# A change to a kernel

A Trainium2 kernel in Tile. Each change is traced through the code before it is run; then its result is given, and at the end why.

## The reference

~~~python
import math
import jax, jax.numpy as jnp
from jax import lax
import numpy as np
D_MODEL = 2048
BATCH = 1
SEQ = 256
DEPTH = 1
CHUNK = 64
N_MIXERS = 2
EPS = 1e-6
GLA_HEADS = 4
GLA_KEY_WIDTH = D_MODEL // 2
GLA_VAL_WIDTH = D_MODEL
GLA_DK = GLA_KEY_WIDTH // GLA_HEADS
GLA_DV = GLA_VAL_WIDTH // GLA_HEADS
GLA_GATE_RANK = 16
GLA_GATE_TEMP = 16.0
GLA_IN_WIDTH = 2 * GLA_KEY_WIDTH + 2 * GLA_VAL_WIDTH + GLA_GATE_RANK
S5_WIDTH = D_MODEL // 2
S5_GROUP = 16
S5_GROUPS = S5_WIDTH // S5_GROUP
S5_STATE = 64
S5_DT_MIN = 1e-3
S5_DT_MAX = 1e-1
S5_EIG_CLIP = -1e-4
MLP_HIDDEN = 4 * D_MODEL
kernel_name = "hybrid_gla_s5_stream_block"
def _rmsnorm(x, g):
    xf = x.astype(jnp.float32)
    y = xf * lax.rsqrt(jnp.mean(xf * xf, axis=-1, keepdims=True) + EPS)
    return (y * g.astype(jnp.float32)).astype(x.dtype)
def _gla_mixer(h, w_in, w_gate_up, b_gate, o_norm, w_out):
    bsz, seq, _ = h.shape
    nc = seq // CHUNK
    proj = h @ w_in
    q, k, v, r, g_low = jnp.split(
        proj,
        [GLA_KEY_WIDTH, 2 * GLA_KEY_WIDTH, 2 * GLA_KEY_WIDTH + GLA_VAL_WIDTH,
         2 * GLA_KEY_WIDTH + 2 * GLA_VAL_WIDTH], axis=-1)
    log_a = jax.nn.log_sigmoid((g_low @ w_gate_up + b_gate).astype(jnp.float32)) / GLA_GATE_TEMP
    def to_chunks(t, dh):
        return t.reshape(bsz, nc, CHUNK, GLA_HEADS, dh).transpose(1, 0, 3, 2, 4).astype(jnp.float32)
    qc = to_chunks(q, GLA_DK) * (GLA_DK ** -0.5)
    kc = to_chunks(k, GLA_DK)
    vc = to_chunks(v, GLA_DV)
    ac = to_chunks(log_a, GLA_DK)
    cum = jnp.cumsum(ac, axis=3)
    total = cum[:, :, :, -1:, :]
    k_dec = kc * jnp.exp(total - cum)
    chunk_decay = jnp.exp(total[:, :, :, 0, :])
    def step(state, xs):
        q_c, k_c, v_c, d_c = xs
        state = d_c[..., None] * state + jnp.einsum('bhck,bhcv->bhkv', k_c, v_c)
        return state, jnp.einsum('bhck,bhkv->bhcv', q_c, state)
    s0 = jnp.zeros((bsz, GLA_HEADS, GLA_DK, GLA_DV), jnp.float32)
    _, o = lax.scan(step, s0, (qc, k_dec, vc, chunk_decay))
    o = o * lax.rsqrt(jnp.mean(o * o, axis=-1, keepdims=True) + EPS) * o_norm.astype(jnp.float32)
    o = o.transpose(1, 0, 3, 2, 4).reshape(bsz, seq, GLA_VAL_WIDTH).astype(h.dtype)
    return (o * jax.nn.silu(r)) @ w_out
def _s5_mixer(h, w_in, lam_re, lam_im, log_dt, b_re, b_im, c_re, c_im, d_skip, w_out):
    bsz, seq, _ = h.shape
    u = (h @ w_in).astype(jnp.float32)
    ug = u.reshape(bsz, seq, S5_GROUPS, S5_GROUP)
    lr = jnp.minimum(lam_re.astype(jnp.float32), S5_EIG_CLIP)
    li = lam_im.astype(jnp.float32)
    dt = jnp.exp(log_dt.astype(jnp.float32))[:, None]
    mag = jnp.exp(lr * dt)
    ang = li * dt
    ab_re = mag * jnp.cos(ang)
    ab_im = mag * jnp.sin(ang)
    den = lr * lr + li * li
    nr = ab_re - 1.0
    f_re = (nr * lr + ab_im * li) / den
    f_im = (ab_im * lr - nr * li) / den
    br = b_re.astype(jnp.float32)
    bi = b_im.astype(jnp.float32)
    bb_re = f_re[..., None] * br - f_im[..., None] * bi
    bb_im = f_re[..., None] * bi + f_im[..., None] * br
    bu_re = jnp.einsum('gnc,blgc->blgn', bb_re, ug)
    bu_im = jnp.einsum('gnc,blgc->blgn', bb_im, ug)
    a_re = jnp.broadcast_to(ab_re, bu_re.shape)
    a_im = jnp.broadcast_to(ab_im, bu_im.shape)
    def combine(e1, e2):
        a1r, a1i, b1r, b1i = e1
        a2r, a2i, b2r, b2i = e2
        return (a2r * a1r - a2i * a1i,
                a2r * a1i + a2i * a1r,
                a2r * b1r - a2i * b1i + b2r,
                a2r * b1i + a2i * b1r + b2i)
    _, _, x_re, x_im = lax.associative_scan(combine, (a_re, a_im, bu_re, bu_im), axis=1)
    y = (jnp.einsum('gcn,blgn->blgc', c_re.astype(jnp.float32), x_re)
         - jnp.einsum('gcn,blgn->blgc', c_im.astype(jnp.float32), x_im))
    y = y.reshape(bsz, seq, S5_WIDTH) + d_skip.astype(jnp.float32) * u
    y = jax.nn.gelu(y).astype(h.dtype)
    val, gate = jnp.split(y @ w_out, 2, axis=-1)
    return val * jax.nn.sigmoid(gate)
def _sq_relu_mlp(h, w_up, w_down):
    a = jax.nn.relu(h @ w_up)
    return (a * a) @ w_down
def setup_inputs(seed: int = 0) -> dict:
    key = jax.random.key(seed)
    ks = jax.random.split(key, 24)
    n_gla = len(range(0, DEPTH, N_MIXERS))
    n_s5 = len(range(1, DEPTH, N_MIXERS))
    res_scale = (2 * DEPTH) ** -0.5
    def nrm(k, shape, scale):
        return jax.random.normal(k, shape, jnp.float32) * scale
    def gain(k, shape):
        return 1.0 + 0.02 * jax.random.normal(k, shape, jnp.float32)
    lam_im0 = math.pi * jnp.arange(S5_STATE, dtype=jnp.float32)
    return {
        'x': jax.random.normal(ks[0], (BATCH, SEQ, D_MODEL), jnp.float32),
        'gla_norm': gain(ks[1], (n_gla, D_MODEL)),
        'gla_w_in': nrm(ks[2], (n_gla, D_MODEL, GLA_IN_WIDTH), D_MODEL ** -0.5),
        'gla_w_gate_up': nrm(ks[3], (n_gla, GLA_GATE_RANK, GLA_KEY_WIDTH), GLA_GATE_RANK ** -0.5),
        'gla_b_gate': 1.0 + 0.1 * jax.random.normal(ks[4], (n_gla, GLA_KEY_WIDTH), jnp.float32),
        'gla_o_norm': gain(ks[5], (n_gla, GLA_DV)),
        'gla_w_out': nrm(ks[6], (n_gla, GLA_VAL_WIDTH, D_MODEL), GLA_VAL_WIDTH ** -0.5 * res_scale),
        's5_norm': gain(ks[7], (n_s5, D_MODEL)),
        's5_w_in': nrm(ks[8], (n_s5, D_MODEL, S5_WIDTH), D_MODEL ** -0.5),
        's5_lam_re': -0.5 + 0.01 * jax.random.normal(ks[9], (n_s5, S5_GROUPS, S5_STATE), jnp.float32),
        's5_lam_im': lam_im0 + 0.01 * jax.random.normal(ks[10], (n_s5, S5_GROUPS, S5_STATE), jnp.float32),
        's5_log_dt': jax.random.uniform(ks[11], (n_s5, S5_GROUPS), jnp.float32,
                                        minval=math.log(S5_DT_MIN), maxval=math.log(S5_DT_MAX)),
        's5_b_re': nrm(ks[12], (n_s5, S5_GROUPS, S5_STATE, S5_GROUP), (2 * S5_GROUP) ** -0.5),
        's5_b_im': nrm(ks[13], (n_s5, S5_GROUPS, S5_STATE, S5_GROUP), (2 * S5_GROUP) ** -0.5),
        's5_c_re': nrm(ks[14], (n_s5, S5_GROUPS, S5_GROUP, S5_STATE), (2 * S5_STATE) ** -0.5),
        's5_c_im': nrm(ks[15], (n_s5, S5_GROUPS, S5_GROUP, S5_STATE), (2 * S5_STATE) ** -0.5),
        's5_d': jax.random.normal(ks[16], (n_s5, S5_WIDTH), jnp.float32),
        's5_w_out': nrm(ks[17], (n_s5, S5_WIDTH, 2 * D_MODEL), S5_WIDTH ** -0.5 * res_scale),
        'mlp_norm': gain(ks[18], (DEPTH, D_MODEL)),
        'mlp_w_up': nrm(ks[19], (DEPTH, D_MODEL, MLP_HIDDEN), D_MODEL ** -0.5),
        'mlp_w_down': nrm(ks[20], (DEPTH, MLP_HIDDEN, D_MODEL), MLP_HIDDEN ** -0.5 * res_scale),
        'final_norm': gain(ks[21], (D_MODEL,)),
    }
def reference(x, gla_norm, gla_w_in, gla_w_gate_up, gla_b_gate, gla_o_norm, gla_w_out,
              s5_norm, s5_w_in, s5_lam_re, s5_lam_im, s5_log_dt, s5_b_re, s5_b_im,
              s5_c_re, s5_c_im, s5_d, s5_w_out, mlp_norm, mlp_w_up, mlp_w_down, final_norm):
    h = x
    for i in range(DEPTH):
        j = i // N_MIXERS
        if i % N_MIXERS == 0:
            h = h + _gla_mixer(_rmsnorm(h, gla_norm[j]), gla_w_in[j], gla_w_gate_up[j],
                               gla_b_gate[j], gla_o_norm[j], gla_w_out[j])
        else:
            h = h + _s5_mixer(_rmsnorm(h, s5_norm[j]), s5_w_in[j], s5_lam_re[j], s5_lam_im[j],
                              s5_log_dt[j], s5_b_re[j], s5_b_im[j], s5_c_re[j], s5_c_im[j],
                              s5_d[j], s5_w_out[j])
        h = h + _sq_relu_mlp(_rmsnorm(h, mlp_norm[i]), mlp_w_up[i], mlp_w_down[i])
    return _rmsnorm(h, final_norm)
_drawn_inputs = setup_inputs
def setup_inputs(seed=0):
    import zlib
    import numpy as np
    out = dict(_drawn_inputs(seed))
    spreads = {}
    factors = {'gla_norm': 3.213,
     'gla_b_gate': 2.736,
     'gla_o_norm': 6.637,
     'mlp_norm': 12.239,
     'final_norm': 7.629}
    for name, (base, spread) in spreads.items():
        noise = np.random.default_rng([zlib.crc32(name.encode()), seed]).standard_normal(out[name].shape)
        drawn = base * np.exp(spread * noise) if base else spread * noise
        out[name] = __import__('jax').numpy.asarray(drawn.astype(out[name].dtype))
    for name, factor in factors.items():
        out[name] = (out[name] * factor).astype(out[name].dtype)
    return out
~~~

## The kernel

This version passes the check below. Parts that the changes do not touch are left out, as marked.

~~~python
from collections import deque
from contextlib import ExitStack, contextmanager
import concourse.bass as bass
import concourse.tile as tile
from concourse import mybir
from concourse._compat import with_exitstack
from concourse.masks import make_identity
F32 = mybir.dt.float32
F32R = mybir.dt.float32r
AF = mybir.ActivationFunctionType
ALU = mybir.AluOpType
P = 128
T = 256
NT = T // P
D = 2048
KT = D // P
HEADS = 4
# ... lines 18 to 21 left out
CHUNK = 64
GATE_TEMP = 16.0
HID = 8192
EPS = 1e-6
G = 1024
GT = 512
WMAX = G + RANK
SLOT = 1088
WRAP = 16
ROW = 320
CUT = 12
OFF = 48
EVEN = (5, 6)
MR = 2 * GT
ROUNDS = HID // MR
WARM = 8
FINE = 3
@with_exitstack
def tile_gla_mlp(ctx, tc, x, xt, cols, w_vg, w_in, w_gate, w_out, w_up, w_down, final_norm, out):
    nc = tc.nc
    const = ctx.enter_context(tc.tile_pool(name="const", bufs=1))
    big = ctx.enter_context(tc.tile_pool(name="big", bufs=2))
    mid = ctx.enter_context(tc.tile_pool(name="mid", bufs=1))
    wpool = ctx.enter_context(tc.tile_pool(name="wpool", bufs=5))
# ... lines 46 to 51 stand in the diff
    def acc_banks(n):
        acc_free.rotate(-n)
        return [psum_bank(acc_free[k - n]) for k in range(n)]
# ... lines 55 to 66 stand in the diff
    last_mm, newest, ordered = [None], [None], [False]
    last_load, last_hi, last_lo, last_sum, last_end = [None], [None], [None], [None], [None]
    def copy_hi(to, raw):
        with ExitStack() as order:
            if last_end[0]:
                order.enter_context(tc.issue_after(last_end[0]))
            if ordered[0]:
                order.enter_context(tc.issue_after(last_hi[0].ins))
            last_hi[0] = nc.scalar.copy(to, raw)
    def slots():
        return [wpool.tile([P, SLOT], F32R, tag=i, name=i) for i in ("hi", "lo")]
    def parts(raw, n, to, pieces=None):
        hi, lo = to
        for s in (slice(*p) for p in pieces or [(0, n)]):
            copy_hi(hi[:, s], raw[:, s])
            with ExitStack() as order:
                if last_sum[0]:
                    order.enter_context(tc.issue_after(last_sum[0]))
                last_lo[0] = nc.vector.tensor_tensor(lo[:, s], raw[:, s], hi[:, s].bitcast(F32), op=ALU.subtract)
        return hi, lo
    n_raw = [None]
    def raw_tile():
        if n_raw[0] is not None:
            n_raw[0] += 1
            if n_raw[0] % 7 == 0:
                return wpool.tile([P, G], F32, tag="more", name="raw", bufs=1)
        return wpool.tile([P, WMAX], F32, tag="raw", name="raw", bufs=6)
    def weights(src, n, pieces=None, room=None, gap=None):
        to = room or slots()
        raw = raw_tile()
        loads, pieces = pieces or ([(0, n)], [(0, n)])
        for s in (slice(*p) for p in loads):
            dst = raw[:, s]
            if len(src.shape) == 3:
                dst = dst.rearrange("p (i c) -> p i c", i=2)
                with ExitStack() as order:
                    if n_raw[0] == 7:
                        order.enter_context(tc.issue_after(last_load[0].ins))
                    last_load[0] = nc.sync.dma_start(out=dst, in_=src)
                between = SLOT - OFF - 2 * GT if gap else 0
                to = [a[:, OFF - between : OFF + 2 * GT + between].rearrange("p (i c) -> p i c", i=2)[:, :, between:] for a in to]
                copy_hi(to[0], dst)
                with ExitStack() as order:
                    if last_sum[0]:
                        order.enter_context(tc.issue_after(last_sum[0]))
                    last_lo[0] = nc.vector.tensor_tensor(to[1], dst, to[0].bitcast(F32), op=ALU.subtract)
                return to
            else:
                last_load[0] = (nc.sync if last_load[0] else nc.scalar).dma_start(out=dst, in_=src[:, s])
        return parts(raw, n, to, pieces)
    def halves(o, x, w, first, last):
        n = w.shape[-1]
        for c in range(0, n, T) if n % T == 0 else (0,):
            m = slice(c, c + T) if n % T == 0 else slice(0, n)
            nc.tensor.matmul(o[:, m], x, w[:, m], start=first and c == 0, stop=last, skip_group_check=True)
# ... lines 122 to 144 left out
    def pair_of(w, kp, c0, even):
        return weights(w[2 * kp * P : 2 * (kp + 1) * P, c0 : c0 + GT].rearrange("(i p) c -> p i c", p=P), 2 * GT, gap=kp in even)
    def turned(row, w, c0, even=(0,), acc=None):
        acc = acc or acc_banks(GT // P // 2)
        for kp in range(KT // 2):
            wh, wl = pair_of(w, kp, c0, even)
            for i in range(2):
                kt = 2 * kp + i
                ah, al = row(kt)
                for j in range(GT // P):
                    s = slice(j * P, (j + 1) * P)
                    o = acc[j // 2][:, j % 2 * T : (j % 2 + 1) * T]
                    for n, (u, m) in enumerate(((wh, ah), (wh, al), (wl, ah))):
                        nc.tensor.matmul(
                            o, u[:, i, s], m, start=kt == 0 and n == 0 and j % 2 == 0,
                            stop=kt == KT - 1 and n == 2, skip_group_check=True,
                        )
# ... lines 162 to 167 stand in the diff
        order.insert(a, EVEN[0])
        order.insert(b, EVEN[1])
        return order
    def rows(w, c0, n=G, r0=0):
        return lambda kt: w[r0 + kt * P : r0 + (kt + 1) * P, c0 : c0 + n]
    colt = const.tile([P, 44], F32, name="colt")
    nc.scalar.dma_start(out=colt, in_=cols)
    g1 = lambda kt: colt[:, kt : kt + 1]
    g2 = lambda kt: colt[:, KT + kt : KT + kt + 1]
    go = lambda i: colt[:, 2 * KT + i : 2 * KT + i + 1]
# ... lines 178 to 181 left out
    for _ in range(WARM):
        nc.tensor.matmul(warm[:, :P], ones, ones, start=True, stop=True)
    one = const.tile([P, 1], F32, name="one")
    nc.scalar.copy(one, ones[:, :1])
# ... lines 186 to 189 left out
    zz = big.tile([P, 2, 8, T], F32, tag="C", name="zz")
    kab = big.tile([P, 2, 8, T], F32, tag="C", name="kab")
    xs = [
        [
            big.tile([P, n * ROW + 64], F32R, tag=k + i, name="x" + k, bufs=1)[:, OFF : OFF + n * ROW].rearrange("p (k t) -> p k t", t=ROW)
            for i in "hl"
        ]
        for k, n in (("A", CUT), ("E", KT - CUT))
# ... lines 198 to 209 left out
    def wrap_input(part, lo, hi):
        h, l = (a[:, lo:hi] for a in xs[part])
        nc.scalar.copy(h[:, :, T : T + WRAP], h[:, :, :WRAP].bitcast(F32))
        nc.vector.tensor_copy(l[:, :, T : T + WRAP], l[:, :, :WRAP].bitcast(F32))
    def from_bank(dst, bank):
        b = bank.rearrange("p (i t) -> p i t", i=2)
        nc.scalar.copy(dst[:, :, WRAP:T], b[:, :, : T - WRAP])
# ... lines 217 to 222 left out
    def input_tile(kt):
        if kt in x_loads:
            s = slice(x_done[0], x_loads[kt])
            with ExitStack() as order:
                if kt >= 7:
                    order.enter_context(tc.issue_after(last_load[0].ins))
                nc.sync.dma_start(out=xr[:, s, :], in_=xv[:, s, :])
            x_done[0] = x_loads[kt]
        with ExitStack() as order:
            if kt >= FINE:
                order.enter_context(tc.issue_after(last_hi[0].ins))
                order.enter_context(tc.issue_after(last_lo[0].ins))
# ... lines 235 to 237 left out
    def split_input(kt):
# ... lines 239 to 242 left out
        nc.vector.scalar_tensor_tensor(l, xr[:, kt, :], g1(kt), h.bitcast(F32), op0=ALU.mult, op1=ALU.subtract)
        if kt in EVEN:
            i = EVEN.index(kt)
            nc.scalar.copy(xe[:, 0, i], h[:, :P].bitcast(F32))
# ... lines 247 to 256 left out
    def load_h(t, half):
        c = slice(half * G, (half + 1) * G)
        with tc.issue_after(last_load[0].ins):
            nc.sync.dma_start(out=h[:, t, c], in_=x[t * P : (t + 1) * P, c])
    def load_gate():
        for p in (0, 32, 64):
            with tc.issue_after(last_load[0].ins):
# ... lines 264 to 316 left out
    def gate_logits(i):
# ... lines 318 to 321 left out
        for j in range(2):
# ... lines 323 to 326 left out
            nc.vector.tensor_scalar(z1[:, o], s, bg(c), 0.0, op0=ALU.add, op1=ALU.min)
# ... lines 328 to 333 left out
    def gate_log(i):
        o, _ = part(i)
        nc.vector.tensor_tensor(z1[:, o], z1[:, o], z0[:, o], op=ALU.subtract)
    def gate_scan(c):
        for lo, hi, before in ((0, P, 0.0), (T - CHUNK, T, 0.0), (P, T - CHUNK, zz[:, 0, c, T - 1 :])):
            nc.vector.tensor_tensor_scan(
                zz[:, 0, c, lo:hi], ones[:, : hi - lo], zz[:, 1, c, lo:hi], before, op0=ALU.mult, op1=ALU.add
            )
    def gate_spans(i):
        _, c = part(i)
        end = z0c[:, c, 1:3, CHUNK - 1 :].to_broadcast([P, 4, 2, P])
        nc.vector.tensor_tensor(z1v[:, c], end, z0v[:, c], op=ALU.subtract)
    def gate_spans_even():
        nonlocal db
        db = mid.tile([P, 8, 2, CHUNK], F32, tag="db", name="db")
        end = z0c[:, :, 0::3, CHUNK - 1 :].to_broadcast([P, 8, 2, CHUNK])
        nc.vector.tensor_tensor(db, end, z0c[:, :, 0::3, :], op=ALU.subtract)
# ... lines 351 to 362 left out
    for g in gate:
        side.extend([g, nothing])
# ... lines 365 to 369 left out
    for half in range(2):
        acc = turned(stream_x, w_in, KEYW + half * GT, even=(0,) if half else (2, 3), acc=None if half else [aux_bank(), aux_bank()])
        for b in range(2):
            c0 = 4 * half + 2 * b
            from_bank(kab[:, 0, c0 : c0 + 2], acc[b])
    side.extend([lambda c=c: decay_k(c) for c in range(8)])
    QW = T + 3 * CHUNK
    qt = mid.tile([P, 8, QW], F32, tag="qt", name="qt")
    def extend_q(c):
        nc.scalar.copy(qt[:, c, T : T + CHUNK], qt[:, c, CHUNK:P])
        nc.vector.tensor_tensor(
            qt[:, c, T + CHUNK :].rearrange("p (b s) -> p b s", b=2),
            qt[:, c, P:T].rearrange("p (b s) -> p b s", b=2),
            dq[:, c, :].unsqueeze(2).to_broadcast([P, 2, CHUNK]),
            op=ALU.mult,
        )
    for half in range(2):
        acc = turned(stream_x, w_in, half * GT, even=())
        for b in range(2):
            c0 = 4 * half + 2 * b
            from_bank(qt[:, c0 : c0 + 2], acc[b])
        side.extend([lambda c=c: extend_q(c) for c in range(4 * half, 4 * half + 4)])
    at = big.tile([P, 2, HEADS, 3 * P + 64], F32R, tag="C", name="at")
    ath, atl = ([at[:, i, hd, OFF : OFF + 3 * P] for hd in range(HEADS)] for i in range(2))
    def scores(hd, banks=None):
        ba, bb = banks or (aux_bank(), aux_bank())
        c0 = 2 * hd
        def mm(o, k, q):
            for c in range(2):
                nc.tensor.matmul(o, kab[:, k[0], c0 + c, k[1] : k[1] + P], q(qt[:, c0 + c]), start=c == 0, stop=c == 1)
# ... lines 400 to 403 left out
        first, last = slice(0, CHUNK), slice(CHUNK, P)
        for t, parts, b, src, dst, n in (
            (0, slice(0, P), ba, CHUNK, CHUNK, 3 * CHUNK),
            (0, first, bb, P, 0, CHUNK),
            (1, slice(0, P), bb, 0, T, CHUNK),
            (1, last, bb, T - CHUNK, T + CHUNK, CHUNK),
        ):
            o = slice(dst, dst + n)
            nc.scalar.activation(a_h[parts, o], b[parts, src : src + n], AF.Copy, scale=r1[parts, t : t + 1])
            nc.vector.scalar_tensor_tensor(
                a_l[parts, o], b[parts, src : src + n], r1[parts, t : t + 1], a_h[parts, o].bitcast(F32),
                op0=ALU.mult, op1=ALU.subtract,
            )
        for a in (a_h, a_l):
            nc.gpsimd.memset(a[last, :CHUNK].bitcast(F32), 0.0)
            nc.gpsimd.memset(a[first, T + CHUNK :].bitcast(F32), 0.0)
    def two_scores(hd):
        spare = [psum_bank(i, "aux") for i in list(acc_free)[:2]]
# ... lines 422 to 427 stand in the diff
        for c in range(2):
            put_v(acc[t][c], 512, t, G + 512 * c)
    on = big.tile([P, NT, D], F32, tag="C", name="on")
    def attend(hd, t):
        o = aux_bank()
        blocks = [(0, 0)] if t == 0 else [(0, P), (1, T)]
        vs = slice(hd * DV, (hd + 1) * DV)
        n = 0
        for src, lo in blocks:
            a_h, a_l = (a[hd][:, lo : lo + P] for a in (ath, atl))
            for s, v in ((a_h, vh), (a_h, vl), (a_l, vh)):
                halves(o, s, v[:, src, vs], n == 0, n == 3 * len(blocks) - 1)
                n += 1
        ss = st.tile([P, 1], F32, tag="oss", name="oss")
        sq = tmp.tile([P, DV], F32, tag="t512", name="sq", bufs=1)
        nc.scalar.activation(sq, o, AF.Square, scale=r1k[:, t : t + 1], accum_out=ss)
        nc.vector.tensor_scalar(ss, ss, 1.0 / DV, EPS, op0=ALU.mult, op1=ALU.add)
# ... lines 445 to 447 left out
    side.extend([lambda: None] + [lambda hd=hd, t=t: attend(hd, t) for hd in range(HEADS) for t in range(NT)])
    oth = otl = None
    some = mid.tile([P, 7, 512], F32, tag="qt", name="some")
    def gate_out(acc, c0):
        for c in range(2):
            for t in range(NT):
                lo = c0 + 512 * c
                s = some[:, 2 * c + t]
                nc.scalar.activation(s, acc[t][c], AF.Silu, scale=r1[:, t : t + 1])
                nc.vector.tensor_tensor(on[:, t, lo : lo + 512], on[:, t, lo : lo + 512], s, op=ALU.mult)
    S3, S2, S1, S4, A12, A11, A22, A21 = range(8)
    def form_sums(f, tt):
# ... lines 460 to 468 stand in the diff
    def turn_pair(kp, bank, gain, to):
        raw_form = raw_forms[kp == 1]
        for i in range(2):
            s = bank[:, i * T : (i + 1) * T].rearrange("p (t s) -> p t s", t=NT)
            nc.scalar.activation(raw_form[:, A12 + 1 - i :: 2], s, AF.Copy, scale=gain(2 * kp + i))
        form_sums(raw_form, lambda o, x, y, op: nc.vector.tensor_tensor(o, x, y, op=op))
        nc.scalar.copy(to[0], raw_form)
        nc.vector.tensor_tensor(to[1], raw_form, to[0].bitcast(F32), op=ALU.subtract)
    def turn(src, row, gain, q, forms_of=None, banks=None):
        bs = banks or [aux_bank(), aux_bank()]
        for i in range(4):
            kt, b, o = 4 * q + i, bs[i // 2], i % 2 * T
            for t in range(NT):
                newest[0] = nc.tensor.matmul(
                    b[:, o + t * P : o + (t + 1) * P], src[:, t, kt * P : (kt + 1) * P], ident, is_transpose=True,
                    start=i % 2 == t == 0, stop=i % 2 == t == 1, skip_group_check=True,
                ).ins
        for kp in (2 * q, 2 * q + 1):
# ... lines 487 to 489 left out
            for kt in (2 * kp, 2 * kp + 1):
# ... lines 491 to 495 left out
                nc.vector.scalar_tensor_tensor(dl, s, gain(kt), dh.bitcast(F32), op0=ALU.mult, op1=ALU.subtract)
    once_x = lambda kt, t: (plain_x if kt == EVEN[1] else row_x)(kt, t)
    acc = natural(once_x, rows(w_in, 4 * KEYW), G, HALF, order=even_at(0, 6))
    flush()
    gate_out(acc, 0)
    oth, otl = (big.tile([P, KT * T + 192], F32R, tag="B", name="ot" + i) for i in "hl")
    of_pairs = big.tile([P, 4 * G + 64], F32R, tag="C", name="of")[:, OFF:-16].rearrange("p (b i f s) -> p b i f s", b=2, i=2, f=8)
    BOTH = (4, 5)
    def forms_o(kp):
        if kp < 2:
            return [of_pairs[:, kp, i] for i in range(2)]
        return [a[:, OFF : OFF + G].rearrange("p (f s) -> p f s", f=8) for a in (oth, otl)]
# ... lines 508 to 521 left out
    def turns(src, row, gain, q0):
        return [f for q in (q0, q0 + 1) for f in (nothing, lambda q=q: turn(src, row, gain, q))]
    two = lambda a: a.rearrange("p (f s) -> p f s", f=2)
    out_banks = {}
    def begin_out(g):
        for t in range(NT):
            out_banks[g, t] = bank = psum_bank(out_ids[2 * (g % 2) + t])
            nc.scalar.copy(bank, h[:, t, g * GT : (g + 1) * GT])
    def spare_out(g):
        return [psum_bank(out_ids[2 * (1 - g % 2) + t], "aux") for t in range(NT)]
    side.extend([nothing] * 2 + [lambda: (
# ... lines 533 to 535 left out
    side.extend([nothing] * 7 + [lambda: begin_out(0)])
    r_banks = list(acc_free)
    out_ids = r_banks[4:] + r_banks[:4]
    acc = natural(once_x, rows(w_in, 5 * KEYW), G, HALF, order=even_at(3, 5))
    flush()
    gate_out(acc, G)
    hs = const.tile([P, NT, 4], F32, name="hs")
    GROUPS = D // GT
    comb = some[:, 0:3].rearrange("p a b -> p (a b)").rearrange("p (f s) -> p f s", f=6)
    @contextmanager
    def then_mm():
        with ExitStack() as order:
            if last_mm[0]:
                order.enter_context(tc.issue_after(last_mm[0]))
            yield
        last_mm[0] = newest[0]
    def out_group(g, order, summed, between):
        tt = nc.vector.tensor_tensor
        banks = [out_banks[g, t] for t in range(NT)]
        sums_banks = []
        begun = set()
        pending = None
        block = lambda i, n=1: slice(i * T, (i + n) * T)
        def product(bank, o, a, w, n, last=False):
            for x in a[: 2 - n]:
                for d in range(0, w.shape[-1], T):
                    newest[0] = nc.tensor.matmul(
                        bank[:, o + d : o + d + T], x, w[:, d : d + T],
                        start=bank in sums_banks and bank.name not in begun, stop=last, skip_group_check=True,
                    ).ins
                    begun.add(bank.name)
        def products(these, w, last=False):
# ... lines 568 to 571 left out
        for step, kp in enumerate(order):
            by = kp in summed
            raw = raw_tile()[:, : 2 * GT]
            src = w_out[2 * kp * P : 2 * (kp + 1) * P, g * GT : (g + 1) * GT].rearrange("(i p) c -> p i c", p=P)
            if by:
                for i in range(2):
                    last_load[0] = nc.sync.dma_start(out=raw[:, i * GT : (i + 1) * GT], in_=src[:, i])
                nc.gpsimd.dma_start(out=raw[:, :T], in_=src[:, 0, T:], accum_op=ALU.add)
            else:
                last_load[0] = nc.sync.dma_start(out=raw.rearrange("p (i c) -> p i c", i=2), in_=src)
            w = parts(raw, 2 * GT, slots(), [(T * by, 2 * GT)])
            if by:
                if not sums_banks:
                    sums_banks.extend(psum_bank(i) for i in out_ids[4:])
                f = forms_o(kp)
                at = lambda k, f=f: [a[:, k] for a in f]
                p16, p57 = sums_banks
                products([(p16, 0, at(A11), block(1)), (banks[0], T, at(A12), block(3)), (banks[0], 0, at(S4), block(2))], w)
                u = raw.rearrange("p (f s) -> p f s", f=4)
                with tc.issue_after(last_lo[0].ins):
                    weight_sums(u)
            else:
                for t, i in ((0, 0), (0, 1), (1, 0), (1, 1)):
                    products([(banks[t], 0, row_o(2 * kp + i, t), block(2 * i, 2))], w, step == len(order) - 1 and i == 1)
            if pending:
                pending()
                pending = None
            if step in between:
                with tc.issue_after(last_hi[0].ins), tc.issue_after(last_lo[0].ins), then_mm():
                    between[step]()
            if by:
                def pending(u=raw, at=at, final=kp == [k for k in order if k in summed][-1]):
                    to = slots()
                    for a in range(2):
                        copy_hi(*(x.rearrange("p (f s) -> p f s", f=4)[:, a::2] for x in (to[0][:, :G], u)))
                    with tc.issue_after(last_lo[0].ins):
                        last_lo[0] = tt(to[1][:, :G], u, to[0][:, :G].bitcast(F32), op=ALU.subtract)
                    products([
                        (p57, 0, at(S1), block(0)), (p16, T, at(S2), block(2)),
                        (p57, T, at(S3), block(1)), (banks[1], T, at(A22), block(3)),
                    ], to, final)
                    if final:
                        nc.scalar.copy(comb[:, 1:3], two(p16))
                        nc.scalar.copy(comb[:, 0:4:3], two(p57))
                        tt(comb[:, 2], comb[:, 1], comb[:, 2], op=ALU.add)
                        tt(comb[:, 0], comb[:, 0], comb[:, 2], op=ALU.subtract)
                        tt(comb[:, 4], comb[:, 0], comb[:, 3], op=ALU.subtract)
                        tt(comb[:, 5], comb[:, 2], comb[:, 3], op=ALU.add)
        for t in range(NT):
            o = h[:, t, g * GT : (g + 1) * GT].rearrange("p (f s) -> p f s", f=2)
            tt(o, two(banks[t]), comb[:, 4 * t : 4 * t + 2], op=ALU.add)
    def ssq_h(g):
        for t in range(NT):
            sq = tmp.tile([P, GT], F32, tag="t512", name="sq", bufs=1)
            nc.scalar.activation(sq, h[:, t, g * GT : (g + 1) * GT], AF.Square, accum_out=hs[:, t, g : g + 1])
# ... lines 627 to 633 left out
    hth, htl = (big.tile([P, KT, T], F32R, tag="A" + i, name="h" + i, bufs=1) for i in "hl")
# ... lines 635 to 640 left out
    sums = [big.tile([P, 4, T], F32, tag="E" + i, name="sums", bufs=1) for i in "hl"]
    sums += [mid.tile([P, 4, T], F32, tag=i, name="sums") for i in ("db", "ee")]
    r2 = const.tile([P, NT], F32, name="r2")
    def scale2():
# ... lines 645 to 647 left out
        nc.vector.tensor_scalar(ms2, ms2, 1.0 / D, EPS, op0=ALU.mult, op1=ALU.add)
# ... lines 649 to 653 left out
    def last_turn():
        b = psum_bank(others[-1], "row")
        with then_mm():
            for t in range(NT):
                c = slice(t * P, (t + 1) * P)
                newest[0] = nc.tensor.matmul(b[:, c], ones, free_work[:, c], start=True, stop=True).ins
        with then_mm():
            turn(h, turned_h, g2, 3)
        nc.scalar.copy(r2row, b[:, :T])
    side.extend([nothing] * 3 + [scale2, nothing, scale2_diagonals] + [nothing] * 2 + [last_turn])
    KP = MR // P // 2
    work = mid.tile([P, 2 * G + T], F32, tag="qt", name="work")
    form, free_work, r2row = (work[:, slice(*c)] for c in ((0, G), (G, 2 * G), (2 * G, 2 * G + T)))
    acts = [[None] * (KP // 2) for _ in range(ROUNDS)]
    def order_of(m):
# ... lines 669 to 675 stand in the diff
    firsts, others = list(acc_free)[:2], list(acc_free)[2:]
    free = deque([*firsts, *aux_free, *others])
    def matmul(o, x, w, first, last):
        newest[0] = nc.tensor.matmul(o, x, w, start=first, stop=last, skip_group_check=True).ins
    def up():
        ended = deque()
        n_steps = [0]
        def piece():
            if ended:
                with tc.issue_after(last_lo[0].ins), tc.issue_after(last_hi[0].ins):
                    ended.popleft()()
                if n_steps[0] == UPS:
                    last_end[0], last_sum[0] = (i or j for i, j in zip(newest_form, (last_end[0], last_sum[0])))
        for m in range(ROUNDS):
            for q in range(MR // GT):
                taken = [free.popleft() for _ in range(2)]
                acc = [psum_bank(i, "up") for i in taken]
                even = ((4,), (0,))[q] if m == 0 else (6,) if (m, q) in ((ROUNDS // 2 - 1, 0), (ROUNDS - 1, 1)) else ()
                for kp in range(KT // 2):
                    yield from up_step(acc, m * MR + q * GT, kp, even)
# ... lines 696 to 700 left out
                ended.extend(ends(m, q, acc, taken))
# ... lines 702 to 705 left out
    def up_step(acc, c0, kp, even):
        w = pair_of(w_up, kp, c0, even)
        def products(i, n):
            for j in range(GT // P):
                k = 1 - j % 2
                o = acc[j // 2][:, k * T : (k + 1) * T]
                for a in ((hth, htl), (hth,))[n]:
                    matmul(
                        o, w[n][:, i, j * P : (j + 1) * P], a[:, 2 * kp + i],
                        kp == i == n == 0 and a is hth and j % 2 == 0, kp == KT // 2 - 1 and n == 1,
                    )
        for i in range(2):
            with then_mm():
                products(i, 0)
# ... lines 720 to 722 left out
        with then_mm():
            for i in (1, 0) if kp in even else (0, 1):
                products(i, 1)
    newest_form = [None, None]
    def on_act(i):
        newest_form[0] = i.ins
    def on_vector(i):
        newest_form[1] = i.ins
    def ends(m, q, acc, taken):
        act = big.tile([P, 4 * G + 64], F32R, tag="BC"[q], name="act")[:, OFF:-16]
        acts[m][q] = act = act.rearrange("p (b i f s) -> p b i f s", b=2, i=2, f=8)
        normal = []
        def start():
            normal.extend(normalized(acc[b], free_work[:, b * 2 * T : (b + 1) * 2 * T]) for b in range(2))
            free.extend(taken)
        make = lambda b: forms(m, 2 * q + b, normal[b])
        split = lambda b: form_parts(m, 2 * q + b, act[:, b])
        if m == ROUNDS - 1 and q == MR // GT - 1:
# ... lines 741 to 744 left out
    def normalized(bank, s):
        s = s.rearrange("p (i t) -> p i t", i=2)
        on_vector(nc.vector.scalar_tensor_tensor(
            s, bank.rearrange("p (i t) -> p i t", i=2), 0.0, r2row.unsqueeze(1).to_broadcast([P, 2, T]),
# ... lines 749 to 760 left out
    def form_parts(m, kp, act):
# ... lines 762 to 765 left out
        on_act(nc.scalar.copy(oh, x))
        on_vector(nc.vector.tensor_tensor(ol, x, oh.bitcast(F32), op=ALU.subtract))
# ... lines 768 to 772 left out
    def copy_end(to, src):
        with tc.issue_after(last_hi[0].ins), ExitStack() as order:
            if last_end[0]:
                order.enter_context(tc.issue_after(last_end[0]))
            last_end[0] = nc.scalar.copy(to, src).ins
    def going_on(bank, src):
        copy_end(bank, src)
        used.add(bank.name)
        return bank
    P16, B32, P57, BX4 = range(4)
    def home(k, g):
        if k in (P16, P57):
            return sums[g][:, 1:3] if k == P16 else sums[g][:, 0::3]
        return h[:, k // 2, g * GT : (g + 1) * GT].rearrange("p (f s) -> p f s", f=2)
    def begin(k, g):
        i = free.popleft()
        bank = psum_bank(i)
        if k in (B32, BX4) or g in begun:
            copy_end(two(bank), home(k, g))
            used.add(bank.name)
        return i, bank
    cuts = [HALF, [(0, 512), (512, 768), (768, 1024)]]
    acc = [[], []]
    def last_banks(t, cs=slice(0, 2)):
        for lo, hi in cuts[t][cs]:
            acc[t].append(going_on(psum_bank(free.popleft())[:, : hi - lo], h[:, t, G + lo : G + hi]))
    def settle(*ks):
        for k in ks:
            late.pop(k, lambda: None)()
# ... lines 802 to 807 stand in the diff
            if fresh:
                banks = ahead or ({} if n else {k: begin(k, g) for k in (B32, P16)})
                ahead = None
                if m == ROUNDS - 1:
                    flush()
            ends = n + 1 == len(passes) or passes[n + 1][1] != g
            first = min(kp for kp in range(KP) if by_sums(m, g, kp)) if fresh else None
            if fresh:
                quick = first == 0
            for kp in range(KP):
# ... lines 818 to 823 stand in the diff
                            bank = banks[k][1]
                            for x in a[: 2 - n]:
                                for d in range(0, c.stop - c.start, T):
                                    matmul(
                                        bank[:, o + d : o + d + T], x, w[n][:, c.start + d : c.start + d + T],
                                        bank.name not in used, last and n == 1,
                                    )
                                    used.add(bank.name)
# ... lines 832 to 838 stand in the diff
                else:
                    last_load[0] = nc.sync.dma_start(out=raw.rearrange("p (i c) -> p i c", i=2), in_=src)
                w = parts(raw, 2 * GT, slots(), [(T * by_parts, 2 * GT)])
                if fresh and quick and kp < 2:
                    pass
                elif fresh and kp == 0:
                    banks.update({k: begin(k, g) for k in (B32, BX4)})
                elif fresh and kp == first:
                    settle(P16)
                    banks[P16] = begin(P16, g)
                elif fresh and kp > first and P57 not in banks:
                    settle(P57)
                    banks[P57] = begin(P57, g)
                at = lambda f, m=m, kp=kp: stationary(m, kp, f)
                block = lambda i, n=1: slice(i * T, (i + n) * T)
# ... lines 854 to 861 stand in the diff
                        for i in range(2) for k, f in ((B32, (A11, A12)), (BX4, (A21, A22)))
                    ]
                for part in range(2):
                    products(part, these, w)
                if pending:
                    for _ in pending:
                        pass
                    pending = None
                yield
                if fresh and kp == first and not quick and not alone:
# ... lines 872 to 895 stand in the diff
                    yield
                    products(0, late, to)
                    products(1, (*early, *late), to)
# ... lines 899 to 904 stand in the diff
                yield
                if by_parts and not alone:
                    next(rest, None)
                units += 1
                if last:
                    if n + 1 < len(passes):
                        m1, g1 = passes[n + 1]
                        assert by_sums(m1, g1, 0) == bool(ahead)
                    else:
                        last_banks(0)
                if fresh and kp == first + alone and not quick:
                    settle(B32, BX4)
            if ends:
                def end(k, i, bank, g=g):
                    copy_end(home(k, g), two(bank))
                    free.append(i)
                late.update({k: lambda k=k, end=end, of=banks[k]: end(k, *of) for k in range(4)})
                begun.add(g)
                if m == ROUNDS - 1 or m == ROUNDS - 2 and g > 1:
                    late[BX4] = lambda f=late[BX4], g=g: (f(), side.extend(combine(g)))
    def combine(g):
        e = sums[g]
        tt = lambda o, x, y, op: lambda: nc.vector.tensor_tensor(e[:, o], e[:, x], e[:, y], op=op)
        def put(t):
            hv = h[:, t, g * GT : (g + 1) * GT].rearrange("p (i s) -> p i s", i=2)
            nc.vector.tensor_tensor(hv, hv, e[:, :2], op=ALU.add)
        return [
            tt(2, 1, 2, ALU.add), tt(0, 0, 2, ALU.subtract), lambda: put(0),
            tt(1, 2, 3, ALU.add), tt(0, 0, 3, ALU.subtract), lambda: put(1),
        ]
    passes = [(m, g) for m in range(ROUNDS) for g in order_of(m) if m < ROUNDS - 1 or g < 2]
    n_raw[0] = 0
    steps = up()
    for _ in range(2 * LEAD):
        next(steps)
    for _ in down(passes):
        next(steps, None)
    fb = mid.tile([P, D], F32, tag="qt", name="fb")
    nc.scalar.dma_start(out=fb, in_=final_norm.unsqueeze(0).to_broadcast([P, D]))
    hf = big.tile([P, NT, D], F32, tag="Ah", name="hf", bufs=1)
    fs = const.tile([P, NT, 6], F32, name="fs")
    n_fs = [0] * NT
    def square(t, src):
        n = src.shape[-1]
        sq = tmp.tile([P, 512], F32, tag="t512", name="sqf", bufs=1)
        nc.scalar.activation(sq[:, :n], src, AF.Square, accum_out=fs[:, t, n_fs[t] : n_fs[t] + 1])
        n_fs[t] += 1
    def times_gain(t, src, lo):
        n = src.shape[-1]
        nc.vector.tensor_tensor(hf[:, t, lo : lo + n], src, fb[:, lo : lo + n], op=ALU.mult)
    def finish(t, lo, n):
        src = h[:, t, lo : lo + n]
        square(t, src)
        times_gain(t, src, lo)
    KL = MR // P
    LAST, ROOM = 6, 2
    room = big.tile([P, 2, ROOM, G], F32R, tag="Al", name="room", bufs=1)
    def last_step(kt, w, t, c):
        lo, hi = cuts[t][c]
        a = stationary(ROUNDS - 1, kt // 2, (A11, A21)[t] - kt % 2)
        for i, (x, y) in enumerate(((0, 0), (0, 1), (1, 0))):
            halves(acc[t][c], a[x], w[y][:, lo:hi], False, kt == KL - 1 and i == 2)
    side.extend([lambda t=t: finish(t, 0, 512) for t in range(NT)])
    held = []
    for kt in range(KL):
        k = kt - KL + ROOM
        w = weights(rows(w_down, G, G, (ROUNDS - 1) * MR)(kt), G, room=k >= 0 and [room[:, i, k, :] for i in range(2)])
        if kt == 0:
            last_banks(1)
        elif 2 <= kt < 6:
            settle((P16, P57, B32, BX4)[kt - 2])
            if not late:
                side.extend([lambda t=t: finish(t, 512, 512) for t in range(NT)])
        if kt < KL - LAST:
# ... lines 979 to 981 left out
            held.append((kt, w))
        else:
            held.append((kt, w))
            if kt == KL - LAST:
                last_banks(1, slice(2, 3))
                for _ in range(kt):
                    last_step(*held.pop(0), 1, 2)
        pump(3)
    flush()
    for t in range(NT):
        for c, (lo, hi) in enumerate(cuts[t]):
# ... lines 993 to 995 left out
            if hi < G:
                copy_end(h[:, t, G + lo : G + hi], o)
                finish(t, G + lo, hi - lo)
# ... lines 999 to 1004 left out
            last = nc.vector.tensor_scalar(sf, fs[:, t, n_fs[t] - 1 : n_fs[t]], 1.0 / D, some, op0=ALU.mult, op1=ALU.add)
# ... lines 1006 to 1016 left out
def kernel(**inputs):
# ... lines 1018 to 1042 left out
    for name, a in given.items():
        a = _np.ascontiguousarray(a)
        arrays[f"in_{name}"] = a
        args.append(nc.dram_tensor(f"in_{name}", a.shape, _mybir.dt.from_np(a.dtype), kind="ExternalInput").ap())
    args.append(nc.dram_tensor("out_0", (T, D), _mybir.dt.float32, kind="ExternalOutput").ap())
# ... lines 1048 to 1051 left out
~~~

## The check

Each version is built for the chip and then run in the instruction-level simulator with its race detector on. The run must end, and the outputs must be finite and agree with the reference within bounds. A version can fail by a data race, a semaphore race, a deadlock, NaN or inf, wrong values, a read of memory that it has not written, or a refusal by the build. The simulator fills memory that was never written with NaN and refuses most reads of bytes that still belong to an earlier tile. Tile gives a tile its slot at its first write; tiles of one tag take their slots in the order in which the code first writes them, while other ready work may be reordered; a deadlock over slots is found when the kernel is built.

## Change 1, to the kernel above

~~~diff
--- before.py
+++ after.py
@@ -46,6 +46,7 @@
     tmp = ctx.enter_context(tc.tile_pool(name="tmp", bufs=2))
     st = ctx.enter_context(tc.tile_pool(name="st", bufs=3))
     psum = ctx.enter_context(tc.tile_pool(name="psum", bufs=1, space=bass.MemoryType.PSUM))
+    dram = ctx.enter_context(tc.tile_pool(name="dram", bufs=1, space=bass.MemoryType.DRAM))
     acc_free, aux_free = deque(range(6)), deque([6, 7])
     def psum_bank(i, name="acc"):
         return psum.tile([P, 512], F32, tag=f"b{i}", name=name)
@@ -55,12 +56,14 @@
     def aux_bank():
         aux_free.rotate(-1)
         return psum_bank(aux_free[-1], "aux")
-    side = deque()
+    side, jobs = deque(), deque()
     def pump(n=1):
         with tc.issue_after(last_hi[0].ins), tc.issue_after(last_lo[0].ins):
             for _ in range(n):
                 if side:
                     side.popleft()()
+            if jobs:
+                jobs.popleft()()
     def flush():
         while side:
             side.popleft()()
@@ -162,6 +165,35 @@
                 if kt < KT - 1:
                     pump()
         return acc
+    def weight_sums(u):
+        nc.vector.tensor_tensor(u[:, 2], u[:, 0], u[:, 2], op=ALU.subtract)
+        return nc.vector.tensor_tensor(u[:, 1::2], u[:, 1::2], u[:, 2:3].to_broadcast([P, 2, T]), op=ALU.subtract)
+    MADE_OUT = ()
+    MADE_DOWN = ((1, 1), (1, 2), (1, 3))
+    made = {}
+    def make_sums(key, src):
+        made[key] = dram.tile([2, P, G], F32, tag=f"made{len(made)}", name="made")
+        raw, to = [], []
+        def high():
+            raw.append(raw_tile()[:, :G])
+            with tc.issue_after(last_load[0].ins):
+                last_load[0] = nc.sync.dma_start(out=raw[0].rearrange("p (i c) -> p i c", i=2), in_=src)
+            u = raw[0].rearrange("p (f s) -> p f s", f=4)
+            nc.vector.tensor_tensor(u[:, 0], u[:, 0], u[:, 1], op=ALU.add)
+            weight_sums(u)
+            to.extend(slots())
+            nc.scalar.copy(to[0][:, :G], raw[0])
+            nc.gpsimd.dma_start(out=made[key][0], in_=to[0][:, :G].bitcast(F32))
+        def low():
+            nc.vector.tensor_tensor(to[1][:, :G], raw[0], to[0][:, :G].bitcast(F32), op=ALU.subtract)
+            nc.gpsimd.dma_start(out=made[key][1], in_=to[1][:, :G].bitcast(F32))
+        return high, low
+    def make_all():
+        pair = lambda w, c0, g: w[c0 : c0 + 2 * P, g * GT : (g + 1) * GT].rearrange("(i p) c -> p i c", p=P)
+        todo = [make_sums((None, g, kp), pair(w_out, 2 * kp * P, g)) for g, kp in MADE_OUT]
+        todo += [make_sums((ROUNDS - 1, g, kp), pair(w_down, (ROUNDS - 1) * MR + 2 * kp * P, g)) for g, kp in MADE_DOWN]
+        for high, low in todo:
+            jobs.extend([high, low, lambda: None])
     HALF = [(0, 512), (512, 1024)]
     def even_at(a, b):
         order = [kt for kt in range(KT) if kt not in EVEN]
@@ -422,6 +454,7 @@
         scores(hd)
         scores(hd + 1, spare)
     side.extend([nothing] * 4 + [lambda: two_scores(0), nothing, lambda: two_scores(2)])
+    make_all()
     acc = natural(row_x, rows(w_in, 3 * KEYW), G, HALF, order=even_at(9, 11))
     flush()
     for t in range(NT):
@@ -460,9 +493,6 @@
         tt(f[:, S3], f[:, A21], f[:, A11], ALU.subtract)
         tt(f[:, S2 : S1 + 1], f[:, A22 : A22 + 1].to_broadcast([P, 2, P]), f[:, 0::7], ALU.add)
         tt(f[:, S4], f[:, A12], f[:, S2], ALU.subtract)
-    def weight_sums(u):
-        nc.vector.tensor_tensor(u[:, 2], u[:, 0], u[:, 2], op=ALU.subtract)
-        return nc.vector.tensor_tensor(u[:, 1::2], u[:, 1::2], u[:, 2:3].to_broadcast([P, 2, T]), op=ALU.subtract)
     FORMED = (0, 1, 7)
     in_forms = lambda a: a.rearrange("p (f s) -> p f s", f=8)
     raw_forms = [in_forms(some[:, 4:6].rearrange("p a b -> p (a b)")), in_forms(mid.tile([P, G], F32, tag="db", name="form"))]
@@ -669,7 +699,7 @@
         return range(GROUPS)[:: 1 if m % 2 else -1]
     def by_sums(m, g, kp):
         if m == ROUNDS - 1:
-            return (g, kp) in ((0, 2), (0, 3), (1, 2))
+            return (g, kp) in ((0, 2), (0, 3), (1, 1), (1, 2), (1, 3))
         return m < ROUNDS - 2 or g != order_of(m)[-1] or kp == 1
     LEAD = KT + 2
     UPS = ROUNDS * MR // GT * KT // 2
@@ -802,6 +832,7 @@
     def down(passes):
         ahead = pending = None
         quick = False
+        rooms = []
         units = 0
         for n, (m, g) in enumerate(passes):
             fresh = not n or passes[n - 1][1] != g
@@ -818,6 +849,7 @@
                 last = ends and kp == KP - 1
                 alone = units + LEAD >= UPS
                 by_parts = by_sums(m, g, kp)
+                ready = made.get((m, g, kp))
                 def products(n, these, w, banks=banks, last=last):
                     with then_mm():
                         for k, o, a, c in these:
@@ -832,7 +864,17 @@
                 raw = raw_tile()[:, : 2 * GT]
                 c0 = m * MR + 2 * kp * P
                 src = w_down[c0 : c0 + 2 * P, g * GT : (g + 1) * GT].rearrange("(i p) c -> p i c", p=P)
-                if by_parts:
+                if ready is not None:
+                    last_load[0] = nc.sync.dma_start(out=raw[:, T:GT], in_=src[:, 0, T:])
+                    last_load[0] = nc.sync.dma_start(out=raw[:, GT:], in_=src[:, 1])
+                    if not rooms:
+                        for i in "hl":
+                            rooms.extend(big.tile([P, 2, 2, G], F32R, tag="A" + i, name="pre", bufs=1).rearrange("p b i c -> b p i c"))
+                    ready_in = rooms.pop(0)
+                    for i in range(2):
+                        last_load[0] = nc.sync.dma_start(out=ready_in[:, i].bitcast(F32), in_=ready[i])
+                    ready = [ready_in[:, i] for i in range(2)]
+                elif by_parts:
                     for i in range(2):
                         last_load[0] = nc.sync.dma_start(out=raw[:, i * GT : (i + 1) * GT], in_=src[:, i])
                     nc.gpsimd.dma_start(out=raw[:, :T], in_=src[:, 0, T:], accum_op=ALU.add)
@@ -854,8 +896,9 @@
                 if by_parts:
                     these = (P16, 0, at(A11), block(1)), (B32, T, at(A12), block(3)), (B32, 0, at(S4), block(2))
                     u = raw.rearrange("p (f s) -> p f s", f=4)
-                    with tc.issue_after(last_lo[0].ins):
-                        last_sum[0] = weight_sums(u).ins
+                    if not ready:
+                        with tc.issue_after(last_lo[0].ins):
+                            last_sum[0] = weight_sums(u).ins
                 else:
                     these = [
                         (k, 0, at(f[i]), block(2 * i, 2))
@@ -872,24 +915,26 @@
                     settle(P57)
                     banks[P57] = begin(P57, g)
                 ahead_of = passes[n + 1] if last and n + 1 < len(passes) else None
-                def of_sums(u=raw, products=products, at=at, kp=kp, banks=banks, quick=fresh and quick, g=g, then=ahead_of):
+                def of_sums(u=raw, products=products, at=at, kp=kp, banks=banks, quick=fresh and quick, g=g, then=ahead_of, to=ready):
                     nonlocal ahead
-                    to = slots()
+                    copied = not to
+                    to = to or slots()
                     if quick and kp < 2:
                         settle((B32, P16)[kp])
                         if kp == 0:
                             banks[P57] = begin(P57, g)
                     if then and by_sums(*then, 0):
                         ahead = {k: begin(k, then[1]) for k in (B32, P16)}
-                    for a in range(2):
+                    for a in range(2 * copied):
                         copy_hi(*(x.rearrange("p (f s) -> p f s", f=4)[:, a::2] for x in (to[0][:, :G], u)))
                     if quick and kp == 0:
                         settle(P57)
                         banks[BX4] = begin(BX4, g)
                     elif quick and kp == 1:
                         settle(BX4)
-                    with tc.issue_after(last_lo[0].ins):
-                        last_lo[0] = nc.vector.tensor_tensor(to[1][:, :G], u, to[0][:, :G].bitcast(F32), op=ALU.subtract)
+                    if copied:
+                        with tc.issue_after(last_lo[0].ins):
+                            last_lo[0] = nc.vector.tensor_tensor(to[1][:, :G], u, to[0][:, :G].bitcast(F32), op=ALU.subtract)
                     early = (P57, 0, at(S1), block(0)), (P16, T, at(S2), block(2))
                     late = (P57, T, at(S3), block(1)), (BX4, T, at(A22), block(3))
                     products(0, early, to)
@@ -899,6 +944,9 @@
                 if by_parts:
                     if alone:
                         pending = of_sums()
+                        if last and n + 1 == len(passes):
+                            for _ in pending:
+                                pass
                     else:
                         rest = of_sums()
                         next(rest)
~~~

### Trace

1. The diff, in order.
 - A DRAM pool `dram` is added.
 - A deque `jobs` is added, and `pump` pops one job after its side work.
 - `weight_sums` moves up unchanged. `make_sums` and `make_all` are new: DRAM tiles `[2, P, G]` with tags `made0` to `made2`, tags `raw`, `hi`, `lo`, and DMAs from gpsimd.
 - `make_all()` is called before the `3 * KEYW` pass of `natural`.
 - `by_sums` in the last round gains (1, 1) and (1, 3).
 - `down` gains `rooms` (tags `Ah`, `Al`), a `ready` branch, `of_sums(..., to=ready)`, and a drain of `pending` on the last unit.

2. Moved name. Is `weight_sums` defined before use? It now stands beside `turned`, ahead of every caller. `last_load`, `last_hi`, `last_lo`, `raw_tile` and `slots` exist before any pump. Nothing is missing.

3. Arithmetic of the made sums. The ordinary path loads four 256-column blocks and accumulates block 1 of src row 0 onto block 0, so u0 = w0 + w1. `parts` then splits columns T to 2·GT before `weight_sums` runs. `make_sums` loads all four blocks, runs `u[:, 0] + u[:, 1]`, then `weight_sums`: u2 = u0 − u2, then u1 −= u2 and u3 −= u2. These are the same four blocks. The high part is `nc.scalar.copy(to[0][:, :G], raw[0])` and the low part is raw minus high, as in `of_sums`. Values agree.

4. Keys. `MADE_DOWN` entries are (g, kp), and keys are `(ROUNDS - 1, g, kp)` = (7,1,1), (7,1,2), (7,1,3). The lookup is `made.get((m, g, kp))`. The source rows are `(ROUNDS - 1) * MR + 2 * kp * P`, the same as `c0` in `down`. They match.

5. Job slots. `high` holds one `raw` (6 buffers) and one `hi`; `lo` is first written in `low`, one pump later, after at least one other weight tile. First writes per tag still follow code order. Every last access of a job tile comes one pump after its start, so at most one extra tile per tag is carried across a weight step, against 5 and 6 buffers. Could the gpsimd queue block? The DMA in `high` waits for a scalar copy written before it, and the memsets in `scores` wait for earlier code. Code order is a feasible order, so no cycle shows. The body of `natural` is left out, so its count of held slots is unseen.

6. Are the jobs finished before the reads? There are nine jobs, one per pump. The exact pumps of `natural` are left out, but `turned` and the final loop show one per kt, and two more `natural` passes follow. The DRAM tile is written by gpsimd DMAs and read by sync DMAs. The Trainium skill's DMA page says the same queue does not order a DMA that reads what an earlier DMA wrote, and a completion semaphore is needed. The tile is a pool tile, so its read-after-write is tracked and waited on.

7. The `ready` branch. `raw[:, T:GT]` and `raw[:, GT:]` are written; `raw[:, :T]` is not. Is it read? `parts(raw, 2 * GT, slots(), [(T * by_parts, 2 * GT)])` begins at T. `these` uses block(1), block(3) and block(2). `weight_sums(u)` is skipped by `if not ready`, and the copy loop is `range(2 * copied)` = empty, with the subtraction under `if copied`. The unwritten columns stay unread.

8. `rooms`. A tile `[P, 2, 2, G]` takes 16384 bytes per partition, and `hth` is 16·256·4 = 16384, so the tags do not grow. Three pops: `Ah` b0, `Ah` b1, `Al` b0. `ready_in` is `[P, 2, G]` and `ready_in[:, i]` is `[P, G]`; both lie within bounds. The list is filled by iterating an access pattern whose first dim is b; whether that iteration ends is a builder property not printed.

9. Is `hth` dead by then? UPS = 8·2·8 = 128 and LEAD = 18. Passes are 7·4 + 2 = 30, or 120 units; (7,1) is units 116 to 119. At unit 117, 117 + 18 = 135 up steps are accounted for, past 128, so every matmul reading `hth` or `htl` is already written. The `pre` tiles can take the slots. Next come `hf` (`Ah`) and `room` (`Al`): their first writes are in the final loop, after the matmuls on `pre`, provided kp 3's pending work is emitted. The drain `for _ in pending: pass` on the last unit does that.

10. Banks in (7,1). `first` is now 1, `quick` False, and `ahead` None, since `by_sums(7, 1, 0)` is False and the assert holds.
 - kp 0 begins B32 and BX4 (4 late + 2 = 6 held).
 - kp 1 settles P16 and begins it (6).
 - kp 1 is `alone`, so its `of_sums` stays pending.
 - kp 2 settles P57 and begins it before draining pending, so `banks[P57]` exists. At its end `kp == first + alone` settles B32 and BX4 (4 held).
 - kp 3 drains kp 2's work, then its own, then `last_banks(0)` takes two.
 All four late keys find a bank. `settle` inside the final loop pops each once.

11. Stop flags. kp 3 now marks stop on P16 in `these` before `early` writes columns T onward of P16. Earlier rounds already end on a by-sums kp 3 with this sequence, and start comes only from `used`, so no partial sum is cleared.

12. Forms. `at(S1)` and the rest for (7, kp 1) need the S forms. Earlier, round 7 used sums only on kp 2 and 3. `forms`, `form_parts` and `stationary` are left out, so whether they consult `by_sums` is unseen, and no verdict rests on them.

13. Operand legality. The sync DMA writes `ready_in[:, i].bitcast(F32)` from an F32 DRAM tile. The skill's DMA page makes a float32r destination a cast that only gpsimd may do, and the bitcast keeps it a plain copy. Matmul then reads F32R bytes last written as F32. A printed precedent exists for a memset, not for a DMA, in `nc.gpsimd.memset(a[last, :CHUNK].bitcast(F32), 0.0)`, whose bytes `attend` feeds to matmul. The bits themselves were rounded when `to[0]` was written.

14. Forecast. No certain fault appears on the printed lines. The riskiest new access is the `pre` tiles taking `hth`'s and `htl`'s slots, closed by the count 117 + 18 > 128 and by the drain of `pending`. Remaining doubt: a build refusal over the F32-written F32R operand or the iteration in `rooms.extend`, and the unseen forms of kp 1. A pass is the likelier result.

Verdict before the run: it passes the check (chance of passing: 75 in 100).

### Result

The version passed the check. It also gave the right result on a Trainium2 chip.

## Why change 1 passed

A near version gave wrong values:

~~~text
output 0 (1, 256, 2048): relative error 9.995e-02 (under 2e-2 is asked for); farthest at (0, 83, 581): -17.881446838378906 for -8.396227836608887
~~~

From that version to this one:

~~~diff
--- before.py
+++ after.py
@@ -35,5 +35,5 @@
 MR = 2 * GT
 ROUNDS = HID // MR
-WARM = 7
+WARM = 8
 FINE = 3
 @with_exitstack
@@ -170,14 +170,13 @@
         return nc.vector.tensor_tensor(u[:, 1::2], u[:, 1::2], u[:, 2:3].to_broadcast([P, 2, T]), op=ALU.subtract)
     MADE_OUT = ()
-    MADE_DOWN = ((0, 1), (1, 1), (1, 2), (1, 3))
+    MADE_DOWN = ((1, 1), (1, 2), (1, 3))
     made = {}
     def make_sums(key, src):
         made[key] = dram.tile([2, P, G], F32, tag=f"made{len(made)}", name="made")
         raw, to = [], []
-        def load():
-            raw.append(wpool.tile([P, G], F32, tag="more", name="raw", bufs=1))
-            for i in range(2):
-                nc.gpsimd.dma_start(out=raw[0][:, i * GT : (i + 1) * GT], in_=src[:, i])
         def high():
+            raw.append(raw_tile()[:, :G])
+            with tc.issue_after(last_load[0].ins):
+                last_load[0] = nc.sync.dma_start(out=raw[0].rearrange("p (i c) -> p i c", i=2), in_=src)
             u = raw[0].rearrange("p (f s) -> p f s", f=4)
             nc.vector.tensor_tensor(u[:, 0], u[:, 0], u[:, 1], op=ALU.add)
@@ -189,15 +188,11 @@
             nc.vector.tensor_tensor(to[1][:, :G], raw[0], to[0][:, :G].bitcast(F32), op=ALU.subtract)
             nc.gpsimd.dma_start(out=made[key][1], in_=to[1][:, :G].bitcast(F32))
-        return load, high, low
+        return high, low
     def make_all():
         pair = lambda w, c0, g: w[c0 : c0 + 2 * P, g * GT : (g + 1) * GT].rearrange("(i p) c -> p i c", p=P)
         todo = [make_sums((None, g, kp), pair(w_out, 2 * kp * P, g)) for g, kp in MADE_OUT]
         todo += [make_sums((ROUNDS - 1, g, kp), pair(w_down, (ROUNDS - 1) * MR + 2 * kp * P, g)) for g, kp in MADE_DOWN]
-        for load, high, low in todo:
-            if jobs:
-                jobs[-1] = lambda then=load, first=jobs[-1]: (first(), then())
-            else:
-                jobs.append(load)
-            jobs.extend([lambda: None, high, low])
+        for high, low in todo:
+            jobs.extend([high, low, lambda: None])
     HALF = [(0, 512), (512, 1024)]
     def even_at(a, b):
@@ -705,5 +700,5 @@
     def by_sums(m, g, kp):
         if m == ROUNDS - 1:
-            return (g, kp) in ((0, 1), (0, 2), (0, 3), (1, 1), (1, 2), (1, 3))
+            return (g, kp) in ((0, 2), (0, 3), (1, 1), (1, 2), (1, 3))
         return m < ROUNDS - 2 or g != order_of(m)[-1] or kp == 1
     LEAD = KT + 2
@@ -950,4 +945,7 @@
                     if alone:
                         pending = of_sums()
+                        if last and n + 1 == len(passes):
+                            for _ in pending:
+                                pass
                     else:
                         rest = of_sums()
~~~

The easiest place to break is the last unit, round 7, g = 1, kp = 3. The change puts `(1, 3)` in `by_sums`, and that unit is `alone`, since 119 + 18 exceeds 128. It therefore runs `pending = of_sums()`, which only creates a generator. Its body runs when the next kp iterates `pending`, and after kp 3 of the last pass there is no next kp.

The new lines `if last and n + 1 == len(passes):` and `for _ in pending: pass` run it there. Before the change kp 3 of that pass was an ordinary unit and drained kp 2's generator.

The near version has `(1, 3)` in both tables but lacks this drain. Four products of kp 3, S1, S2, S3 and A22, are never issued. The banks were written and are finite, so no memory rule is broken and values are simply wrong. The farthest element, column 581, lies in columns 512 to 1023, the group g = 1, where this cause loses its products.

The near version also differs in `WARM`, in key `(0, 1)` and in how jobs load. None was run alone, but none of them drops a product in g = 1 by the printed lines. The deciding rule is Python's: the body of a generator does nothing until it is iterated.

The trace in hindsight. The forecast was right. Steps 9 and 10 decided it: step 9 says "The drain `for _ in pending: pass` on the last unit does that", and step 10 has kp 3 drain its own work before `last_banks(0)`. The trace valued the drain for slot order; the near run shows the products themselves depend on it. Recounted: 128 up steps, 120 units, 16384 bytes, nine jobs, 6 banks then 4. Step 12 rested on left-out lines, as did parts of 5 and 6. The pass settles the doubts about iterating in `rooms.extend`, the F32-written F32R operand and the forms of kp 1.

To carry over. When a change lets the last trip of a loop defer work to a generator that the next trip drains, check that something after or in that last trip iterates it.
